# A change to a kernel

A Trainium2 kernel in raw Bass. Each change is traced through the code before it is run; then its result is given, and at the end why.

## The inputs

From the reference program:

~~~python
D_MODEL = 1024
BATCH = 1
SEQ = 512
DEPTH = 2
GRID_W = 64
CTX_LEN = 256
D_FF = 4 * D_MODEL
N_MOD = 6
MLA_HEADS = 8
QK_NOPE = 64
QK_ROPE = 32
QK_DIM = QK_NOPE + QK_ROPE
V_DIM = 64
MLA_WIDTH = MLA_HEADS * V_DIM
Q_LORA = 256
KV_LORA = 128
AXIS_DIM = QK_ROPE // 2
ROPE_THETA = 10000.0
Q_BLOCK = 128
SM_SCALE = 1.0 / math.sqrt(QK_DIM)
CONF_WIDTH = 256
CONF_K = 31
SC_WIDTH = 256
SC_K = 3
MIX_WIDTH = MLA_WIDTH + CONF_WIDTH + SC_WIDTH
Q_END = Q_LORA
KV_START = Q_END
KV_END = KV_START + KV_LORA
ROPE_END = KV_END + QK_ROPE
CONF_END = ROPE_END + 2 * CONF_WIDTH
IN_WIDTH = CONF_END + 3 * SC_WIDTH
EPS = 1e-6
DN_HEADS = 4
DN_DK = 128
DN_DV = 128
DN_CONV = 4
DN_CHUNK = 64
DN_WIDTH = DN_HEADS * DN_DV
POOL_WINDOWS = (2, 4, 8, 16)
POOL_GROUP = 128
POOL_WIDTH = POOL_GROUP * len(POOL_WINDOWS)
SA_HEADS = 4
SA_HEAD_DIM = 128
SA_WIDTH = SA_HEADS * SA_HEAD_DIM
IDX_HEADS = 4
IDX_DIM = 64
TOPK_MAX = 256
NORM_EPS = 1e-6
N_BRANCH = 3
BRANCH_WIDTH = 512
def setup_inputs(seed=0):
    out = dict(first_inputs(seed))
    for name, value in second_inputs(seed + 1).items():
        if name != "x":
            out[name + "_2"] = value
    return out
def setup_inputs(seed=0):
    import zlib
    import numpy as np
    out = dict(_drawn_inputs(seed))
    spreads = {}
    factors = {'g_q': 7.514,
     'conf_dw_b': 5.848,
     'conf_ln_g': 3.876,
     'conf_ln_b': 8.0,
     'norm_g_2': 3.262,
     'gate_b_2': 8.0,
     'dn_onorm_2': 8.0,
     'q_norm_2': 8.0,
     'k_norm_2': 8.0}
    for name, (base, spread) in spreads.items():
        noise = np.random.default_rng([zlib.crc32(name.encode()), seed]).standard_normal(out[name].shape)
        drawn = base * np.exp(spread * noise) if base else spread * noise
        out[name] = jnp.asarray(drawn.astype(out[name].dtype))
    for name, factor in factors.items():
        out[name] = (out[name] * factor).astype(out[name].dtype)
    return out
~~~

## The kernel

This version passes the check below. Parts that the changes do not touch are left out, as marked.

~~~python
import math
from contextlib import ExitStack
from itertools import chain
import numpy as np
import concourse.bass as bass
from concourse import mybir
L = 2
NH, QD = 8, 96
BIG = 1.0e30
SMALL = -3.0e38
MARK = -3.3e38
SM1 = 1.0 / math.sqrt(96.0)
# ... lines 13 to 15 left out
ALU, ACT, AX = mybir.AluOpType, mybir.ActivationFunctionType, mybir.AxisListType
# ... lines 17 to 23 left out
def plan():
# ... lines 25 to 28 left out
    def mix(n):
        i = LAYER[n]
        for key in (("zt",) if n == "c1" else ("cf", "zt", "sc", "sb")):
            for row in (512, 0) if (key, n) == ("cf", "l0") else (0, 512):
                block((key, n), "w_in", (i,), row, 4, IN1[key])
        if n != "c1":
            for h in range(2):
                out.append((("wq", n), "w_q_b", (i,), 0, 2, [(384 * h, 384 * h + 384)]))
        out.append((("wkv", n), "w_kv_b", (i,), 0, 1, [(0, 1024)]))
        if n != "c1":
            for h in range(2):
                for row in (512, 0):
                    block(("wo", n, h), "w_o", (i,), row, 4, [(512 * h, 512 * h + 512)])
# ... lines 42 to 83 left out
    at, out = 0, {}
# ... lines 85 to 92 left out
    at, n = places(CONSTS)
# ... lines 94 to 119 left out
    both = np.concatenate([ar, ac], 1)
# ... lines 121 to 129 left out
        self.h, self.n, self.at, self.total = handle, 0, {}, 0
    def up(self, *events):
        self.n += 1
        for e in events:
            self.at[e] = self.n
        return 1
# ... lines 136 to 143 left out
    def wait_ge(self, sig, event):
        value = event if isinstance(event, int) else sig.at[event]
        if self.met.get(sig, 0) < value:
            self.met[sig] = value
            self.e.wait_ge(sig.h, value)
class Blank:
    def wait_ge(self, *a, **k):
        return self
    def then_inc(self, *a, **k):
        return self
# ... lines 154 to 156 left out
    def wait_ge(self, sig, event):
        return None
def run(steps):
    for _ in steps:
        pass
def weave(main, side, rate, late=0.0, finish=True):
    due, left = -rate * late, True
    for gap in main:
        due += rate if gap is None else 0.0
        n = gap or 0
        while due >= 1.0:
            due -= 1.0
            n += 1
        while left and n:
            left = next(side, "end") != "end"
            n -= 1
        yield gap
    if finish and left:
        run(side)
def beside(main, side, at):
    for n, gap in enumerate(main, 1):
        for _ in range(at.count(n)):
            next(side, None)
        yield gap
    run(side)
def onward(steps, n):
    for _ in range(n):
        next(steps)
    return steps
def then(steps, work, *args):
    yield from steps
    work(*args)
# ... lines 189 to 198 left out
class Ctx:
# ... lines 200 to 202 left out
        self.of = {}
# ... lines 204 to 206 left out
        self.offs, at = [], 0
# ... lines 208 to 225 left out
    def settle(self):
# ... lines 227 to 229 left out
        self.slot = {u: n for n, u in enumerate(self.cut)}
    def fetches(self):
        at = {item: n for n, item in enumerate(self.order)}
        def free(item):
            kind, u = item
            if kind == "x":
                return at[("m", (0, 8))]
            if kind == "const":
                return at[("w", self.of[("sb", "c0")][-1])]
# ... lines 239 to 249 stand in the diff
            if n < 0:
                return -1
            old = self.line[n]
            if self.direct(old):
                return at[("w", old)]
            return at[("w", next(w for w in self.line[max(n - AHEAD, 0):] if not self.direct(w)))]
# ... lines 256 to 267 left out
    def turned_o(self, n):
        W = self.WX[0][self.slot.get(self.of[("wo", n, 0)][2], 0) % NS]
        return [W[:, 0:128], W[:, 128:256]]
    def last_read(self, u, part):
        key, n, h = (*self.units[u][0], 0, 0)[0:3]
        at = self.of[(key, n, h)].index(u) if key == "wo" and h == 0 else 4
        nt = 2 if n == "c0" else 4
        return (n, (NH - 1) * nt + 2 * at + part) if 2 * at + part < nt else None
    def s_of(self, u):
        return self.s_raw[self.pos.get(u, 0) % NR]
    def before_in_slot(self, u):
        n = self.slot[u] - NS
        return self.cut[n] if n >= 0 else None
# ... lines 281 to 289 stand in the diff
        return divmod(old[-1], 12) if old else None
    def bank(self, key):
        return self.BK[self.where[key]]
    def pair(self, key):
        n = self.where[key]
        return self.PS[:, 512 * n:512 * n + 1024]
    def at(self, off, shape, dt=F32):
# ... lines 297 to 310 left out
        self.PS = self.stack.enter_context(self.nc.psum_tensor("ps", [128, 4096], F32))
        self.BK = [self.PS[:, 512 * n:512 * n + 512] for n in range(8)]
        a = self.base
        (self.X,), a = self.row(a, [[128, 4, 1024]])
# ... lines 315 to 330 left out
        self.MROW, mix = self.row(a, [[128, 128]] * 2)
# ... lines 332 to 397 left out
    def head_parts(self, n, h):
        Q, K, b = self.QT[h % 2], self.KT[h % 2], h % 2
        if n == "c0":
# ... lines 401 to 406 stand in the diff
        nt = 2 if n[0] == "c" else 4
        return self.Z8[:, 0:416 * nt].rearrange("p (t n) -> p t n", t=nt)
# ... lines 409 to 427 left out
def pe_program(P, c):
    p = P.e
    loaded, gemm, turned, product = c.s["loaded"], c.s["gemm"], c.s["turned"], c.s["product"]
# ... lines 431 to 438 left out
    def bank(ring, key, *freed, held=False):
        n = next(n for n in ring if n not in kept)
        ring.remove(n)
        ring.append(n)
        if held:
            kept.add(n)
        opened(n, freed)
        c.where[key] = n
        return c.BK[n]
# ... lines 448 to 450 left out
    def pair(ring, key, *freed):
        n = next(n for n in ring if n % 2 == 0 and n + 1 in ring)
        for m in (n, n + 1):
            ring.remove(m)
            ring.append(m)
            opened(m, freed)
        c.where[key] = n
        return c.pair(key)
    def turns(outs, srcs, *events):
        for o, s in zip(outs, srcs):
            last = p.transpose(o, s, ident)
        last.then_inc(turned.h, turned.up(*events))
# ... lines 463 to 493 left out
    def mods(i, lo, hi, ring):
        def turn(g):
            B = bank(ring, ("mt", i, g), (dve, ("mcol", i, g)))
            P.wait_ge(act, ("mrow", i, g))
            p.transpose(B[:, 0:98], c.MROW[g % 2][0:98, :], ident[0:98, 0:98]).then_inc(
                turned.h, turned.up(("mt", i, g)))
# ... lines 500 to 525 left out
        x, nt, scale, shift, scratch, prev, read = prep_of(c, n)
# ... lines 527 to 529 left out
        x, nt, scale, shift, scratch, prev, read = prep_of(c, n)
# ... lines 531 to 540 left out
        B = bank(main, ("rb", n), (act, ("rb", n)))
# ... lines 542 to 559 left out
    def row_of(n, i, m, s):
        Q = pair(main, ("row", n), (act, ("row", n)))
# ... lines 562 to 566 left out
    def attention(n, nk, nt, tail):
        rope = n[0] == "l"
        heads = [6, 7]
        k0s = list(range(0, nk, 4))
        def load_head(h):
            Q = pair(heads, ("head", n, h))
            at = c.where[("head", n, h)]
            free[at], free[at + 1] = ((dve, ("ql", n, h)),), ((dve, ("ktr", n, h, 0)),)
            kept.add(at)
            if h >= 2:
                P.wait_ge(dve, ("kt", n, h - 1))
            turns([Q[0:96, 128 * t:128 * t + 128] for t in range(nt)],
                  [c.QTM[:, t, 96 * h:96 * h + 96] for t in range(nt)], ("qt", n, h))
            turns([Q[0:64, 512 + 128 * j:640 + 128 * j] for j in range(min(4, nk))],
                  [c.KTM[:, j, 64 * h:64 * h + 64] for j in range(min(4, nk))], ("kt", n, h, 0))
        def load_rest(h):
# ... lines 583 to 585 left out
            Q = c.pair(("head", n, h))
# ... lines 587 to 592 left out
            if h == 0:
                for k0 in k0s:
# ... lines 595 to 597 left out
                    turns([R[0:96, 128 * j:128 * j + 128] for j in range(min(4, nk - k0))],
                          [c.KTM[:, k0 + j, 448:544] for j in range(min(4, nk - k0))], ("kt", n, "r", k0))
        def logits(u):
            h, t = divmod(u, nt)
            na, nh = (1, 128 * nk) if nk <= 4 else (2, 64 * nk)
# ... lines 603 to 618 stand in the diff
            h, t = divmod(u, nt)
            Q = c.pair(("u", n, u))
            P.wait_ge(dve, ("v", n, nt - 1))
# ... lines 622 to 624 left out
                    P.wait_ge(dve, ("pT", n, v))
            for j in range(nk):
                for d, PT in enumerate((c.turned_p(n, t), c.PT[(h // 2 * nt + t) % 2])):
# ... lines 628 to 638 stand in the diff
        load_head(0)
        load_rest(0)
        n_u = NH * nt
        for u in range(n_u + 5):
            if u < n_u:
                logits(u)
            if odd(u - 2, nt):
# ... lines 646 to 662 stand in the diff
        if c0:
            src = c.M1
            P.wait_ge(pool, ("m1", n, t))
            P.wait_ge(gemm, ("end", ("sb", n)))
# ... lines 667 to 670 left out
        turns([B[:, 128 * k:128 * k + 128] for k in range(4)], [src[:, 128 * k:128 * k + 128] for k in range(4)],
              ("put", n, c0, t))
    def conv_tail(n, nt, ring):
        for t in range(nt):
# ... lines 675 to 677 left out
            P.wait_ge(dve, ("sb", n, 1))
# ... lines 679 to 684 left out
    def mix(n):
        nt = 2 if n[0] == "c" else 4
# ... lines 687 to 710 left out
        if not short:
# ... lines 712 to 720 left out
            for t in range(nt):
                Q = pair(ring, ("q", n, t), (act, ("q", n, t)))
# ... lines 723 to 734 left out
        for t in range(nt):
            Q = pair(ring, ("kv", n, t), (act, ("k", n, t)), (dve, ("v", n, t)))
# ... lines 737 to 742 left out
    def heads(n):
        nt, nk = (2, 2) if n[0] == "c" else (4, 6)
        tail = conv_tail(n, nt, [6, 7])
        yield from attention(n, nk, nt, tail)
        run(tail)
    def merged(n):
        nt = 2 if n[0] == "c" else 4
# ... lines 750 to 754 left out
        nt = 2 if n[0] == "c" else 4
# ... lines 756 to 759 left out
        i, nt = LAYER[n], 2 if n[1] == "c" else 4
# ... lines 761 to 784 left out
        kn, T, Lm, LT, AT, TT, X = D[0:7]
        q = (i, n)
        B = bank(side, ("d1", q), (dve, ("kn", q)), held=True)
        P.wait_ge(dve, ("silu", i, "va", 3))
        turn4(B, kT, ("d1", q))
        B = bank(side, ("d2", q), (dve, ("qn", q)), held=True)
# ... lines 791 to 793 left out
        B = bank(side, ("d3", q), (act, ("gr", q)), held=True)
# ... lines 795 to 799 left out
        B = bank(side, ("d4", q), (dve, ("vb", q)), held=True)
# ... lines 801 to 803 left out
        B = bank(side, ("d5", q), (act, ("kT", q)), held=True)
        P.wait_ge(dve, ("kn", q))
        turn4(B, kn, ("d5", q))
        B = bank(side, ("d6", q), (act, ("qT", q)), held=True)
# ... lines 808 to 811 left out
        B = bank(side, ("d7", q), (dve, ("L", q)), held=True)
        P.wait_ge(act, ("kT", q))
        mm4(B, kT, kT, ("d7", q))
        B = bank(side, ("d8", q), (dve, ("A", q)), held=True)
# ... lines 816 to 819 left out
        B = bank(side, ("d9", q), (act, ("LT", q)), held=True)
# ... lines 821 to 852 left out
        B = bank(side, ("h1", q), (act, ("u", q)), held=True)
# ... lines 854 to 856 left out
        B = bank(side, ("h2", q), (act, ("w", q)), held=True)
# ... lines 858 to 863 left out
        B = bank(side, ("h3", q), (dve, ("vn", q)), held=True)
# ... lines 865 to 869 left out
        B = bank(side, ("h4", q), (dve, ("on", q)), held=True)
# ... lines 871 to 884 left out
        B = bank(side, ("h6", q), (dve, ("dn", q)), held=True)
# ... lines 886 to 934 left out
        B = c.BK[7]
# ... lines 936 to 1003 left out
        B = bank(side, ("sy", i, t), (dve, ("sy", i, t)))
# ... lines 1005 to 1035 left out
    P.wait_ge(dve, "cleared")
    norm_rows()
    g = onward(prep("c0"), 3)
# ... lines 1039 to 1058 stand in the diff
    run(beside(weave(project("l0"), both(rest, g, 4), 0.45), only(g, 3), (21, 24, 26)))
    run(weave(mlp("mc0", prep("ml0"), 0.8), g, 0.5))
    run(mlp("ml0", prep("c1"), 0.4))
    keys = onward(mix("c1"), 8)
    run(mods(1, 5, 6, main[2:4]))
# ... lines 1064 to 1070 stand in the diff
    run(mods(1, 10, 12, main[2:4]))
    g = onward(prep("ml1"), 5)
    run(weave(mlp("ml1", iter(()), 0.0), g, 0.5))
    for i in range(L):
        run(layer(i))
def odd(u, nt):
    return 0 <= u < NH * nt and u // nt % 2 == 1
# ... lines 1078 to 1097 left out
def act_program(A, c):
    a = A.e
    loaded, inputs, gemm, turned, product = c.s["loaded"], c.s["inputs"], c.s["gemm"], c.s["turned"], c.s["product"]
    w_hi, act, dve, pool = c.s["w_hi"], c.s["act"], c.s["dve"], c.s["pool"]
    upto = [0]
    def cut(u, ahead=AHEAD):
        while upto[0] < len(c.cut) and c.pos[c.cut[upto[0]]] <= c.pos[u] + ahead:
# ... lines 1105 to 1110 left out
            if c.units[w][0][0] == "wo" and w == c.of[c.units[w][0]][2] and c.units[w][0][2] == 0:
                n = c.units[w][0][1]
                A.wait_ge(turned, ("ob", n, NH * (2 if n == "c0" else 4) - 1))
# ... lines 1114 to 1124 left out
    def mods(i, lo, hi):
        for g in range(lo, hi):
            if 12 * i + g >= 2:
                A.wait_ge(turned, ("mt", *divmod(12 * i + g - 2, 12)))
            A.wait_ge(product, ("mod", i, g))
            a.activation(c.MROW[g % 2][0:98, :], c.bank(("mod", i, g))[0:98, 0:128], ACT.Copy).then_inc(
                act.h, act.up(("mrow", i, g)))
            yield
# ... lines 1133 to 1138 left out
        x, nt, scale, shift, scratch, prev, read = prep_of(c, n)
# ... lines 1140 to 1158 left out
    def prep(n, squared=False):
        x, nt, scale, shift, scratch, prev, read = prep_of(c, n)
        T = 128 * nt
        def high(k):
            B = c.bank(("pt", n, k))[:, 0:T]
            A.wait_ge(dve, ("pn", n, k))
            if read and prep_order(n)[0]:
                A.wait_ge(gemm, ("w", c.of[read][prep_order(n).index(k) // 2]))
# ... lines 1167 to 1189 left out
    def row_of(n):
        if n[0] != "m":
            A.wait_ge(product, ("o", n, NH * (2 if n[0] == "c" else 4) - 1))
        A.wait_ge(product, ("row", n))
        a.activation(c.ROW[n][:, :], c.pair(("row", n)), ACT.Copy).then_inc(act.h, act.up(("row", n)))
    def attention(n, nk, nt, tail):
        k0s = list(range(0, nk, 4))
        def load_head(h):
            QH, QL, KH, KL = c.head_parts(n, h)
            Q, w = c.pair(("head", n, h)), 128 * min(4, nk)
            A.wait_ge(turned, ("qt", n, h))
            if h >= 2:
                A.wait_ge(product, ("lg", n, nt * (h - 1) - 1))
            a.activation(QH[:, 0:128 * nt], Q[0:96, 0:128 * nt], ACT.Copy).then_inc(act.h, act.up(("qt", n, h)))
            A.wait_ge(turned, ("kt", n, h, 0))
            a.activation(KH[0:64, 0:w], Q[0:64, 512:512 + w], ACT.Copy).then_inc(act.h, act.up(("kh", n, h, 0)))
        def load_rest(h):
            QH, QL, KH, KL = c.head_parts(n, h)
            Q = c.pair(("head", n, h))
            for k0 in k0s[1:]:
                w = 128 * (nk - k0)
                A.wait_ge(turned, ("kt", n, h, k0))
                a.activation(KH[0:64, 128 * k0:128 * k0 + w], Q[0:64, 0:w], ACT.Copy).then_inc(
                    act.h, act.up(("kh", n, h, k0)))
            if h == 0:
                for k0 in k0s:
                    kn = min(4, nk - k0)
                    A.wait_ge(turned, ("kt", n, "r", k0))
                    a.activation(KH[64:96, 128 * k0:128 * (k0 + kn)],
                                 c.bank(("kr", n, k0))[64:96, 0:128 * kn], ACT.Copy).then_inc(
                        act.h, act.up(("kh", n, "r", k0)))
        def logits(u):
            na, nh = (1, 128 * nk) if nk <= 4 else (2, 64 * nk)
            nm, rs = (c.st[:, 32 + 4 * (u % 3) + j:33 + 4 * (u % 3) + j] for j in (1, 2))
            lg = c.pair(("u", n, u)).rearrange("p (a n) -> p a n", a=2)[:, 0:na, 0:nh]
            A.wait_ge(dve, ("nm", n, u))
            if u >= 2:
                A.wait_ge(turned, ("pT", n, u - 2))
            a.activation(c.PP[u % 2][:, 0:128 * nk].rearrange("p (a n) -> p a n", a=na), lg, ACT.Exp, bias=nm,
                         scale=SM1, accum_out=rs).then_inc(act.h, act.up(("ex", n, u)))
        def turn(u):
            e = min(512, 128 * nk)
            PT, old = turned_p(c, n, u, nt)
            A.wait_ge(turned, ("pT", n, u))
            if old is not None:
                A.wait_ge(product, ("o", n, old))
            a.activation(PT[:, 0:e], c.pair(("u", n, u))[:, 0:e], ACT.Copy).then_inc(act.h, act.up(("pT", n, u)))
        def finish(t):
            A.wait_ge(dve, ("o", n, (NH - 1) * nt + t))
# ... lines 1239 to 1247 left out
        A.wait_ge(gemm, ("end", ("sb", n)))
        load_head(0)
        load_rest(0)
        n_u = NH * nt
# ... lines 1252 to 1274 stand in the diff
        a.activation(c.AH[:, c0:c0 + 4, 128 * t:128 * t + 128],
                     c.bank(("put", n, c0, t)).rearrange("p (c n) -> p c n", c=4), ACT.Copy).then_inc(
            act.h, act.up(("mh", n, c0, t)))
# ... lines 1278 to 1301 left out
    def mix(n):
        i, nt = LAYER[n], 2 if n[0] == "c" else 4
# ... lines 1304 to 1315 left out
        def zt(b):
            A.wait_ge(gemm, (("zt", n), b))
            a.activation(z[:, b, :], c.bank((("zt", n), b))[:, 0:416], ACT.Copy).then_inc(act.h, act.up(("z", n, b)))
        def sc(b):
            if b < 2:
                A.wait_ge(gemm, (("sc", n), b))
                a.activation(c.H2[:, b, 1:1 + T], c.bank((("sc", n), b))[:, 0:T], ACT.Copy).then_inc(
# ... lines 1323 to 1364 left out
        if not short:
            yield from product_gemm(("sb", n), 2, 8, lambda b: None)
            for t in range(nt):
                A.wait_ge(product, ("q", n, t))
                A.wait_ge(dve, ("x", "c0", 1)) if n == "l0" else A.wait_ge(dve, ("krc", "c1")) if n == "l1" else None
                a.activation(c.QTM[:, t, :].rearrange("p (a n) -> p a n", a=2),
                             c.pair(("q", n, t)).rearrange("p (a n) -> p a n", a=2)[:, :, 0:384], ACT.Copy).then_inc(
# ... lines 1372 to 1374 left out
        for t in range(nt):
            A.wait_ge(product, ("kv", n, t))
            a.activation(c.KTM[:, t_off + t, 0:512].rearrange("p (h n) -> p h n", h=8),
                         c.pair(("kv", n, t)).rearrange("p (h n) -> p h n", h=8)[:, :, 0:64], ACT.Copy).then_inc(
# ... lines 1379 to 1381 left out
    def heads(n):
        nt, nk = (2, 2) if n[0] == "c" else (4, 6)
        tail = conv_tail(n, nt)
        yield from attention(n, nk, nt, tail)
        run(tail)
# ... lines 1387 to 1394 left out
    def mlp(n, ahead, rate, sums=iter(())):
        nt = 2 if n[1] == "c" else 4
        def relu(g, h, b):
            def high(b):
# ... lines 1399 to 1402 left out
                a.activation(c.BH[n][:, kk, :], c.bank((("w1", n, g, h), b))[:, 0:128 * nt], ACT.Copy).then_inc(
# ... lines 1404 to 1434 left out
        T, Lm, LT, AT, TT, X = (D[j][:, :, :] for j in range(1, 7))
# ... lines 1436 to 1612 left out
    def attend(i, t):
        nk = 128 * (t + 1)
        for hp in range(2):
            q = (i, t, hp)
            nm, rs = (c.st2[:, 16 + 2 * j:18 + 2 * j] for j in (1, 2))
            yield
            for j in range(2):
                A.wait_ge(dve, ("nm", q))
# ... lines 1621 to 1660 left out
    cut(c.of[("cf", "c0")][0], 0)
    run(mods(0, 1, 2))
    onward(g, 2)
    steps = beside(beside(mix("c0"), g, (1, 2, 3, 9, 11, 13, 15)), mods(0, 4, 5), (48,))
    for n in (2, 3):
# ... lines 1666 to 1680 stand in the diff
    run(beside(weave(project("l0"), both(rest, g, 4), 0.45), only(g, 3), (21, 24, 26)))
    run(weave(mlp("mc0", prep("ml0", True), 0.8, squares("ml0")), g, 0.5))
    run(mlp("ml0", prep("c1", True), 0.4, squares("c1")))
    keys = onward(mix("c1"), 7)
    sums = onward(squares("l1"), 2)
    onward(keys, 1)
    run(mods(1, 5, 6))
    run(sums)
    g = onward(prep("l1", True), 1)
    cut(c.of[("cf", "l1")][0], 1)
# ... lines 1691 to 1697 stand in the diff
    run(mods(1, 10, 12))
    g = onward(prep("ml1"), 5)
    run(weave(mlp("ml1", iter(()), 0.0), g, 0.5))
# ... lines 1701 to 1703 left out
def dve_program(V, c):
    v = V.e
    loaded, inputs, gemm, turned, product = c.s["loaded"], c.s["inputs"], c.s["gemm"], c.s["turned"], c.s["product"]
# ... lines 1707 to 1715 left out
    def mods(i, lo, hi):
        def turn(g):
            at = 4 * mod_group(g)
            V.wait_ge(turned, ("mt", i, g))
            v.tensor_tensor(c.MODS[:, i, at:at + 4, :],
                            c.bank(("mt", i, g))[:, 0:128].rearrange("p (a b) -> p a b", a=4)[:, :, 0:2],
                            c.c1("b_mod", i)[:, at:at + 4].unsqueeze(2).to_broadcast([128, 4, 2]),
                            ALU.add).then_inc(dve.h, dve.up(("mcol", i, g)))
        for g in range(lo, hi):
            if g > lo:
                turn(g - 1)
            yield
        turn(hi - 1)
    def prep(n):
        x, nt, scale, shift, scratch, prev, read = prep_of(c, n)
# ... lines 1731 to 1749 left out
            v.tensor_tensor(c.st[:, 0:4], c.st[:, 0:4], c.st[:, 4:8], ALU.add).then_inc(dve.h, dve.up(("both", n)))
# ... lines 1751 to 1769 left out
    def residual(n, apart=0, late=0):
        nt = 2 if "c" in n else 4
# ... lines 1772 to 1812 left out
    def attention(n, nk, nt, tail):
        k0s = list(range(0, nk, 4))
        def load_head(h):
            QH, QL, KH, KL = c.head_parts(n, h)
            Q, w, T = c.pair(("head", n, h)), 128 * min(4, nk), 128 * nt
            if h >= 2:
                V.wait_ge(product, ("lg", n, nt * (h - 1) - 1))
            V.wait_ge(act, ("qt", n, h))
            v.tensor_tensor(QL[:, 0:T], Q[0:96, 0:T], QH[:, 0:T].bitcast(F32), ALU.subtract).then_inc(
                dve.h, dve.up(("ql", n, h)))
            V.wait_ge(act, ("kh", n, h, 0))
            v.tensor_tensor(KL[0:64, 0:w], Q[0:64, 512:512 + w], KH[0:64, 0:w].bitcast(F32), ALU.subtract).then_inc(
                dve.h, dve.up(("ktr", n, h, 0), ("kt", n, h)))
        def load_rest(h):
            QH, QL, KH, KL = c.head_parts(n, h)
            Q = c.pair(("head", n, h))
# ... lines 1829 to 1833 left out
            if h == 0:
                for k0 in k0s:
                    w, at = 128 * min(4, nk - k0), 128 * k0
                    V.wait_ge(act, ("kh", n, "r", k0))
                    v.tensor_tensor(KL[64:96, at:at + w], c.bank(("kr", n, k0))[64:96, 0:w],
                                    KH[64:96, at:at + w].bitcast(F32), ALU.subtract).then_inc(
                        dve.h, dve.up(("ktr", n, "r", k0), ("kt", n, h)))
            if h == 1:
                _, _, H0, L0 = c.head_parts(n, 0)
                V.wait_ge(dve, ("ktr", n, "r", k0s[-1]))
                v.tensor_copy(KH[64:96, 0:128 * nk], H0[64:96, 0:128 * nk]).then_inc(dve.h, dve.up())
                v.tensor_copy(KL[64:96, 0:128 * nk], L0[64:96, 0:128 * nk]).then_inc(
                    dve.h, dve.up(("kt", n, h)))
        def logits(u):
# ... lines 1848 to 1857 stand in the diff
            V.wait_ge(product, ("o", n, u))
            if m >= 2:
                V.wait_ge(turned, ("ob", n, (m - 2) // nt * 2 * nt + nt + (m - 2) % nt))
            v.tensor_copy(c.turned_o(n)[m % 2], c.pair(("u", n, u))[:, 896:1024]).then_inc(
                dve.h, dve.up(("oc", n, u)))
        def share(u):
            h, t = divmod(u, nt)
            at = 44 + h // 2 % 2 * 8 + 2 * t
            return at, at + h % 2
# ... lines 1867 to 1877 stand in the diff
            src = c.Z8[:, 512 * t:512 * t + 512]
            V.wait_ge(pool, ("ar", n, t))
            v.tensor_scalar(src, src, c.CST[:, t, 14:15], None, ALU.mult).then_inc(dve.h, dve.up(("at", n, t)))
        def turn(u):
            rs, (_, ri) = c.st[:, 34 + 4 * (u % 3):35 + 4 * (u % 3)], share(u)
            V.wait_ge(act, ("ex", n, u))
            if u >= 4 * nt:
                V.wait_ge(dve, ("o", n, u - 4 * nt + (0 if u // nt % 2 else nt)))
            v.reciprocal(c.st[:, ri:ri + 1], rs).then_inc(dve.h, dve.up(("ri", n, u)))
            if nk > 4:
                PT, old = turned_p(c, n, u, nt)
                V.wait_ge(turned, ("pT", n, u))
                if old is not None:
                    V.wait_ge(product, ("o", n, old))
                v.tensor_copy(PT[:, 512:128 * nk], c.pair(("u", n, u))[:, 512:128 * nk]).then_inc(
                    dve.h, dve.up(("pT", n, u)))
        V.wait_ge(act, ("k", n, nt - 1))
        V.wait_ge(gemm, ("end", ("sb", n)))
        load_head(0)
# ... lines 1897 to 1920 stand in the diff
        nt = 2 if n[0] == "c" else 4
        B = c.bank(("put", n, c0, t)).rearrange("p (c n) -> p c n", c=4)
# ... lines 1923 to 1940 left out
    def mix(n):
        i, nt = LAYER[n], 2 if n[0] == "c" else 4
# ... lines 1943 to 1965 left out
        def sc(b):
# ... lines 1967 to 1970 left out
            V.wait_ge(gemm, (("sc", n), b))
# ... lines 1972 to 1980 left out
        def sb(b):
            S = c.S2[:, b, 0:T]
            V.wait_ge(gemm, (("sb", n), b))
            V.wait_ge(dve, ("s2", n, b))
            v.tensor_tensor(S, c.bank((("sb", n), b))[:, 0:T], S, ALU.mult).then_inc(dve.h, dve.up(("sb", n, b)))
        def value(t):
            V.wait_ge(product, ("kv", n, t))
            V.wait_ge(act, ("k", n, t))
            v.tensor_copy(c.VB[:, t_off + t, :].rearrange("p (h n) -> p h n", h=8),
                          c.pair(("kv", n, t)).rearrange("p (h n) -> p h n", h=8)[:, :, 64:128]).then_inc(
# ... lines 1991 to 2028 left out
    def heads(n):
        nt, nk = (2, 2) if n[0] == "c" else (4, 6)
        tail = conv_tail(n, nt)
        yield from attention(n, nk, nt, tail)
        run(tail)
    def project(n):
        nt = 2 if n[0] == "c" else 4
# ... lines 2036 to 2044 left out
        nt = 2 if n[1] == "c" else 4
# ... lines 2046 to 2049 left out
                v.tensor_tensor(c.BL[n][:, kk, :], c.bank((("w1", n, g, h), b))[:, 0:128 * nt],
                                c.BH[n][:, kk, :].bitcast(F32), ALU.subtract).then_inc(
                    dve.h, dve.up(("bl", n, g, kk)))
# ... lines 2053 to 2090 left out
        kn, T, Lm, LT, AT, TT, X = (D[j][:, :, :] for j in range(7))
# ... lines 2092 to 2128 left out
        v.tensor_tensor(X, Lm, mask(lev[:, 0, :]), ALU.mult).then_inc(dve.h, dve.up(("l0", q)))
# ... lines 2130 to 2345 left out
    def normed(i, key, TM):
        rac, ras = (c.con(w).rearrange("p (t n) -> p t n", t=4) for w in ("rac", "ras"))
        g = c.r2({"kc": "k_norm_2", "qc": "q_norm_2"}[key], i).unsqueeze(1).to_broadcast([128, 4, 128])
        def heads(b):
            return TM[:, b, :].rearrange("p (h n) -> p h n", h=4)
        def scaled(b):
            V.wait_ge(pool, ("nr", i, key, b))
            v.tensor_tensor(heads(b), heads(b), bc(c.st[:, 16 + 4 * b:20 + 4 * b]), ALU.mult).then_inc(
                dve.h, dve.up(("nx", i, key, b)))
            V.wait_ge(dve, ("nx", i, key, b))
            v.tensor_tensor(heads(b), heads(b), g, ALU.mult).then_inc(dve.h, dve.up(("ng", i, key, b)))
# ... lines 2357 to 2363 left out
        for b in range(4):
            ss, rr = c.st[:, 4 * b:4 * b + 4], c.st[:, 16 + 4 * b:20 + 4 * b]
            V.wait_ge(act, ("sq", i, key, b))
            v.tensor_reduce(ss, c.SQ[:, :].rearrange("p (h n) -> p h n", h=4), AX.X, ALU.add).then_inc(
                dve.h, dve.up(("sq", i, key, b)))
            V.wait_ge(dve, ("sq", i, key, b))
            v.tensor_scalar(rr, ss, 1.0 / 128, 1e-6, ALU.mult, ALU.add).then_inc(dve.h, dve.up(("nm", i, key, b)))
# ... lines 2371 to 2403 left out
    def attend(i, t):
        nk, cs, bias = 128 * (t + 1), slice(128 * t, 128 * t + 128), c.SEL[t] if t else c.con("cb")
        for hp in range(2):
            q = (i, t, hp)
            mx, nm, rs, ri = (c.st2[:, 16 + 2 * j:18 + 2 * j] for j in range(4))
# ... lines 2409 to 2417 left out
            v.tensor_reduce(mx, c.P2[:, :, 0:nk], AX.X, ALU.max).then_inc(dve.h, dve.up(("mx", q)))
            V.wait_ge(dve, ("mx", q))
            v.tensor_scalar(nm, mx, -SM2, None, ALU.mult).then_inc(dve.h, dve.up(("nm", q)))
# ... lines 2421 to 2476 left out
    steps = beside(beside(mix("c0"), g, (1, 2, 3, 9, 11, 13, 15)), mods(0, 4, 5), (48,))
    for n in (2, 3):
# ... lines 2479 to 2498 stand in the diff
    run(weave(mlp("mc0", prep("ml0"), 0.8), chain(g, residual("l0", 2, 14)), 0.6))
    run(residual("mc0"))
    run(mlp("ml0", prep("c1"), 0.4))
    run(residual("ml0"))
    keys = onward(mix("c1"), 8)
    run(mods(1, 5, 6))
# ... lines 2505 to 2511 stand in the diff
    run(mods(1, 10, 12))
    g = onward(prep("ml1"), 5)
    run(weave(mlp("ml1", iter(()), 0.0), g, 0.5))
    run(residual("ml1"))
    for i in range(L):
        run(layer(i))
def pool_program(G, c):
    g = e = G.e
    loaded, inputs, gemm, turned, product = c.s["loaded"], c.s["inputs"], c.s["gemm"], c.s["turned"], c.s["product"]
# ... lines 2521 to 2548 left out
    def mods(i, lo, hi):
        def turn(g):
            m = g // 6
            if g % 6 in (0, 2):
                h = g % 6 // 2
                sa, at = c.SA1[:, i, m, 4 * h:4 * h + 4, :], 24 * m + 8 + 4 * h
                gp = c.c1(("g_pre_mix", "g_pre_mlp")[m], i)[:, 4 * h:4 * h + 4].unsqueeze(2).to_broadcast([128, 4, 2])
                G.wait_ge(dve, ("mcol", i, g))
                e.tensor_scalar(sa, c.MODS[:, i, at:at + 4, :], 1.0, None, ALU.add).then_inc(
                    pool.h, pool.up(("sa1", i, m, h)))
                G.wait_ge(pool, ("sa1", i, m, h))
                e.tensor_tensor(sa, sa, gp, ALU.mult).then_inc(pool.h, pool.up(("sa", i, m, h)))
            if g % 6 == 5:
                gp = c.c1(("g_post_mix", "g_post_mlp")[m], i).unsqueeze(2).to_broadcast([128, 8, 2])
                G.wait_ge(dve, ("mcol", i, g))
                e.tensor_tensor(c.GP[:, i, m, :, :], c.MODS[:, i, 24 * m + 16:24 * m + 24, :], gp, ALU.mult).then_inc(
                    pool.h, pool.up(("gp", i, m)))
        for g in range(lo, hi):
            if g > lo:
                turn(g - 1)
            yield
        turn(hi - 1)
    def prep(n):
        x, nt, scale, shift, scratch, prev, read = prep_of(c, n)
# ... lines 2573 to 2581 left out
    def residual(n):
        nt = 2 if "c" in n else 4
        G.wait_ge(dve, ("rmean", n))
        root(c.rs[:, 8:8 + nt], ("rr", n))
# ... lines 2586 to 2589 left out
    def attention(n, nk, nt, tail):
# ... lines 2591 to 2594 left out
        n_u = NH * nt
# ... lines 2596 to 2633 left out
    def mix(n):
        nt = 2 if n[0] == "c" else 4
# ... lines 2636 to 2676 left out
    def heads(n):
        nt, nk = (2, 2) if n[0] == "c" else (4, 6)
        tail = conv_tail(n, nt)
        yield from attention(n, nk, nt, tail)
        run(tail)
    def project(n):
        nt = 2 if n[0] == "c" else 4
# ... lines 2684 to 2686 left out
        nt = 2 if n[1] == "c" else 4
# ... lines 2688 to 2698 left out
    def chunk(i, n, D, turn_of):
        kn, T, Lm, LT, AT, TT, X = (D[j][:, :, :] for j in range(7))
# ... lines 2701 to 2718 left out
        G.wait_ge(dve, ("l0", q))
# ... lines 2720 to 2778 left out
    def normed(i, key):
        for b in range(4):
            G.wait_ge(dve, ("nm", i, key, b))
# ... lines 2782 to 2814 left out
    steps = onward(prep("c0"), 3)
    run(mods(0, 0, 1))
    cut(c.of[("cf", "c0")][0], 0)
    run(mods(0, 1, 2))
    onward(steps, 2)
    first = beside(beside(mix("c0"), steps, (1, 2, 3, 9, 11, 13, 15)), mods(0, 4, 5), (48,))
    for n in (2, 3):
# ... lines 2822 to 2836 stand in the diff
    run(weave(mlp("mc0", prep("ml0"), 0.8), then(steps, residual, "l0"), 0.6))
    residual("mc0")
    run(mlp("ml0", prep("c1"), 0.4))
    residual("ml0")
    keys = onward(mix("c1"), 8)
    run(mods(1, 5, 6))
    steps = onward(prep("l1"), 1)
    cut(c.of[("cf", "l1")][0], 1)
# ... lines 2845 to 2851 stand in the diff
    run(mods(1, 10, 12))
    steps = onward(prep("ml1"), 5)
    run(weave(mlp("ml1", iter(()), 0.0), steps, 0.5))
    residual("ml1")
    for i in range(L):
        run(layer(i))
def sp_program(S, c):
    s = S.e
    loaded, ctx, inputs = c.s["loaded"], c.s["ctx"], c.s["inputs"]
    gemm, turned, product, out = c.s["gemm"], c.s["turned"], c.s["product"], c.s["out"]
# ... lines 2862 to 2873 left out
    def fetch_mod(i, g, qs=(0, 1, 2, 3)):
        if (i, g) == (0, 6):
            S.wait_ge(gemm, ("end", ("sb", "c0")))
        if c.mod_before(i, g) is not None:
# ... lines 2878 to 2884 stand in the diff
        if i == 1 and g == 11:
            S.wait_ge(turned, ("put", "l1", 0, 3))
        for q in qs:
# ... lines 2888 to 2912 left out
    to = src["out"].rearrange("b (t p) d -> p (b t) d", p=128)
    for h in range(2):
        for b in range(4):
            S.wait_ge(dve, ("x", "d1", h, b))
            s.dma_start(to[:, b, 512 * h:512 * h + 512], c.X[:, b, 512 * h:512 * h + 512]).then_inc(
# ... lines 2918 to 2930 left out
        for n, (steps, eng) in enumerate(engines):
# ... lines 2932 to 2936 left out
        for steps, eng in engines:
# ... lines 2938 to 2969 left out
def kernel(**inputs):
# ... lines 2971 to 2974 left out
    args = [nc.dram_tensor(k, v.shape, mybir.dt.from_np(v.dtype), kind="ExternalInput").ap()
            for k, v in arrays.items()]
    args.append(nc.dram_tensor("out_0", (1, 512, 1024), mybir.dt.float32, kind="ExternalOutput").ap())
# ... lines 2978 to 2980 left out
~~~

## The check

Each version is built for the chip and then run in the instruction-level simulator with its race detector on. The run must end, and the outputs must be finite and agree with the reference within bounds. A version can fail by a data race, a semaphore race, a deadlock, NaN or inf, wrong values, a read of memory that it has not written, or a refusal by the build. The simulator fills memory that was never written with NaN and refuses most reads of bytes that still belong to an earlier tile.

## Change 1, to the kernel above

~~~diff
--- before.py
+++ after.py
@@ -239,11 +239,11 @@
             if kind == "m":
                 *u, q = u
                 u = tuple(u)
-                if u in ((0, 4), (0, 5)):
-                    return at[("w", self.of[("zt" if u[1] == 4 else "sc", "c0")][q])]
+                if u == (0, 4):
+                    return at[("w", self.of[("sc", "c0")][q])]
                 old = self.mod_before(*u)
                 n = -1 if old is None else at[("m", old)]
-                least = {(0, 6): ("sb", "c0"), (0, 10): ("sb", "l0"), (1, 5): ("w1", "ml0", 3, 0),
+                least = {(0, 6): ("sb", "c0"), (0, 5): ("wkv", "c0"), (1, 1): ("sb", "l0"), (1, 5): ("w1", "ml0", 3, 0),
                          (1, 6): ("w2", "ml0", 3, 1), (1, 11): ("wo", "l1", 0)}.get(u)
                 return max(n, at[("w", self.of[least][-1])]) if least else n
             n = self.pos[u] - NR
@@ -281,9 +281,9 @@
     def mod_slots(self, i, g):
         return [4 * self.mod_set(12 * i + g) + q for q in range(4)]
     def mod_set(self, n):
-        if n < 9:
-            return (0, 1, 2, 3, 0, 2, 4, 0, 2)[n]
-        return {10: 4, 17: 3, 23: 1}.get(n, 0)
+        if n < 13:
+            return (0, 1, 2, 3, 0, 2, 4, 0, 2, 4, 0, 4, 0)[n]
+        return {13: 4, 17: 3, 23: 1}.get(n, 0)
     def mod_before(self, i, g):
         n = 12 * i + g
         old = [m for m in range(n) if self.mod_set(m) == self.mod_set(n)]
@@ -401,6 +401,8 @@
             return Q[:, 0:256], Q[:, 256:512], K[:, 0:256], K[:, 256:512]
         low = self.AL[0:96, 0:3, :].rearrange("p k n -> p (k n)")
         return Q, self.AH[0:96, b, :], K, low[:, 768 * b:768 * b + 768]
+    def turned_back(self, n, u, nt):
+        return self.pair(("u", n, u + 3))[:, 384:512] if u + 3 < NH * nt else self.bank(("ob", n, u))[:, 0:128]
     def latent(self, n):
         if n == "c1":
             return self.QTM[:, :, :].rearrange("p t n -> p (t n)")[:, 0:832].rearrange("p (t n) -> p t n", t=2)
@@ -603,16 +605,21 @@
             QH, QL, KH, KL = c.head_parts(n, h)
             Q = pair([2 * (u % 3), 2 * (u % 3) + 1], ("u", n, u), (act, ("pT", n, u)),
                      *([(dve, ("pT", n, u))] if nk > 4 else []), *([(dve, ("oc", n, u))] if h % 2 else []))
+            if odd(u - 3, nt):
+                P.wait_ge(dve, ("oc", n, u - 3))
+                turns([Q[:, 384:512]], [turned_out(u - 3)], ("ob", n, u - 3))
             P.wait_ge(dve, ("ql", n, h))
             P.wait_ge(dve, ("kt", n, h))
-            for m, (qp, kp) in enumerate(((QH, KH), (QH, KL), (QL, KH))):
-                for j in range(na):
-                    last = p.matmul(Q[:, 512 * j:512 * j + nh], qp[:, 128 * t:128 * t + 128],
-                                    kp[:, nh * j:nh * j + nh], start=m == 0, stop=m == 2)
-            last.then_inc(product.h, product.up(("lg", n, u)))
+            for j in range(na):
+                for part, (qp, kp) in enumerate(((QH, KH), (QH, KL), (QL, KH))):
+                    m = p.matmul(Q[:, 512 * j:512 * j + nh], qp[:, 128 * t:128 * t + 128],
+                                 kp[:, nh * j:nh * j + nh], start=part == 0, stop=part == 2)
+                m.then_inc(product.h, product.up(("lg", n, u, j), *([("lg", n, u)] if j == na - 1 else [])))
         def turn(u):
             Q = c.pair(("u", n, u))
             P.wait_ge(act, ("ex", n, u))
+            if odd(u - 3, nt):
+                P.wait_ge(dve, ("o", n, u - 3))
             turns([Q[:, 128 * j:128 * j + 128] for j in range(nk)],
                   [c.PP[u % 2][:, 128 * j:128 * j + 128] for j in range(nk)], ("pT", n, u))
         def valued(u):
@@ -628,11 +635,13 @@
                     m = p.matmul(Q[64 * d:64 * d + 64, 896:1024], c.VB[:, j, 64 * (h - 1 + d):64 * (h + d)],
                                  PT[:, 128 * j:128 * j + 128], start=j == 0, stop=j == nk - 1)
             m.then_inc(product.h, product.up(("o", n, u)))
+        def turned_out(u):
+            h, t = divmod(u, nt)
+            return c.turned_o(n)[(h // 2 * nt + t) % 2]
         def back(u):
-            h, t = divmod(u, nt)
             B = bank(heads, ("ob", n, u), (dve, ("o", n, u)))
             P.wait_ge(dve, ("oc", n, u))
-            turns([B[:, 0:128]], [c.turned_o(n)[(h // 2 * nt + t) % 2]], ("ob", n, u))
+            turns([B[:, 0:128]], [turned_out(u)], ("ob", n, u))
         P.wait_ge(act, ("k", n, nt - 1))
         if rope:
             P.wait_ge(dve, ("qr", n, nt - 1))
@@ -646,17 +655,17 @@
                 valued(u - 2)
             if u % nt == 2 and u // nt + 1 < NH:
                 load_rest(u // nt + 1)
-            if odd(u - 3, nt):
+            if u >= n_u and odd(u - 3, nt):
                 back(u - 3)
             if 1 <= u <= n_u:
                 turn(u - 1)
             if u >= n_u - nt + 5:
                 put(n, 0, u - 5 - n_u + nt, heads)
-            if u % nt == 1 and u // nt + 1 < NH:
+            next(tail, None)
+            if u % nt == 0 and u // nt + 1 < NH:
                 load_head(u // nt + 1)
                 if nt == 2:
                     load_rest(u // nt + 1)
-            next(tail, None)
             yield
     def put(n, c0, t, ring):
         B = bank(ring, ("put", n, c0, t), (dve, ("ml", n, c0, t)))
@@ -1039,20 +1048,19 @@
     run(mods(0, 0, 1, [0, 1]))
     onward(g, 2)
     run(mods(0, 1, 2, [2, 3]))
-    steps = beside(beside(mix("c0"), g, (1, 2, 3, 9, 11, 13, 15)), mods(0, 4, 5, [2, 6]), (48,))
+    steps = beside(beside(mix("c0"), g, (1, 2, 3, 9, 11, 13, 15)), mods(0, 4, 5, [6, 2]), (48,))
     for n in (2, 3):
         onward(steps, 4)
         run(mods(0, n, n + 1, [c.where[("pt", "c0", k)] for k in (2, 3)]))
     run(steps)
-    rest = onward(weave(heads("c0"), mods(0, 5, 9, [6, 7]), 0.25, -1.0), 2 * NH + 2)
+    rest = onward(beside(heads("c0"), mods(0, 5, 12, [6, 7]), (2, 4, 6, 8, 10, 12, 14)), 2 * NH + 2)
     row_of("c0", 0, 0, 1)
     next(rest)
     g = prep("l0")
     run(beside(weave(project("c0"), both(rest, g, 4), 1.0), only(g, 3), (11, 14, 15)))
-    run(beside(weave(mix("l0"), g, 0.5), mods(0, 9, 10, [2, 6]), (56,)))
-    run(mods(0, 10, 11, [2, 3]))
-    groups = chain(mods(0, 11, 12, [6, 7]), mods(1, 0, 5, [6, 7]))
-    rest = onward(beside(heads("l0"), groups, (3, 8, 13, 18, 23, 28)), 4 * NH + 2)
+    run(beside(weave(mix("l0"), g, 0.5), mods(1, 0, 1, [2, 6]), (56,)))
+    run(mods(1, 1, 2, [2, 3]))
+    rest = onward(beside(heads("l0"), mods(1, 2, 5, [6, 7]), (4, 12, 20)), 4 * NH + 2)
     row_of("l0", 0, 0, 0)
     next(rest)
     g = prep("mc0")
@@ -1064,7 +1072,7 @@
     g = onward(prep("l1"), 5)
     run(beside(weave(mix("l1"), g, 0.5), keys, (20, 36, 56, 56)))
     run(mods(1, 6, 7, [2, 3]))
-    rest = onward(beside(heads("l1"), mods(1, 7, 10, [6, 7]), (4, 9, 14)), 4 * NH + 2)
+    rest = onward(beside(heads("l1"), mods(1, 7, 10, [6, 7]), (4, 12, 20)), 4 * NH + 2)
     row_of("l1", 1, 0, 0)
     next(rest)
     run(weave(project("l1"), rest, 0.4))
@@ -1252,23 +1260,23 @@
         for u in range(n_u + 5):
             if u < n_u:
                 logits(u)
+            if 1 <= u <= n_u:
+                turn(u - 1)
             if u % nt == 2 and u // nt + 1 < NH:
                 load_rest(u // nt + 1)
-            if 1 <= u <= n_u:
-                turn(u - 1)
             if u >= n_u - nt + 5:
                 put(n, 0, u - 5 - n_u + nt)
+            next(tail, None)
             if n_u - nt + 3 <= u < n_u + 3:
                 finish(u - 3 - n_u + nt)
             if u == n_u:
                 cut(c.of[("wq", n)][1])
             if u == n_u + 1:
                 cut(*c.of[("wkv", n)])
-            if u % nt == 1 and u // nt + 1 < NH:
+            if u % nt == 0 and u // nt + 1 < NH:
                 load_head(u // nt + 1)
                 if nt == 2:
                     load_rest(u // nt + 1)
-            next(tail, None)
             yield
     def put(n, c0, t):
         A.wait_ge(dve, ("pg", n, c0, t))
@@ -1666,15 +1674,14 @@
         onward(steps, 4)
         run(mods(0, n, n + 1))
     run(steps)
-    rest = onward(weave(heads("c0"), mods(0, 5, 9), 0.25, -1.0), 2 * NH + 2)
+    rest = onward(beside(heads("c0"), mods(0, 5, 12), (2, 4, 6, 8, 10, 12, 14)), 2 * NH + 2)
     row_of("c0")
     next(rest)
     g = prep("l0")
     run(beside(weave(project("c0"), both(rest, g, 4), 1.0), only(g, 3), (11, 14, 15)))
-    run(beside(weave(mix("l0"), g, 0.5), mods(0, 9, 10), (56,)))
-    run(mods(0, 10, 11))
-    groups = chain(mods(0, 11, 12), mods(1, 0, 5))
-    rest = onward(beside(heads("l0"), groups, (3, 8, 13, 18, 23, 28)), 4 * NH + 2)
+    run(beside(weave(mix("l0"), g, 0.5), mods(1, 0, 1), (56,)))
+    run(mods(1, 1, 2))
+    rest = onward(beside(heads("l0"), mods(1, 2, 5), (4, 12, 20)), 4 * NH + 2)
     row_of("l0")
     next(rest)
     g = prep("mc0")
@@ -1691,7 +1698,7 @@
     onward(g, 4)
     run(beside(weave(mix("l1"), g, 0.5), keys, (20, 36, 56, 56)))
     run(mods(1, 6, 7))
-    rest = onward(beside(heads("l1"), mods(1, 7, 10), (4, 9, 14)), 4 * NH + 2)
+    rest = onward(beside(heads("l1"), mods(1, 7, 10), (4, 12, 20)), 4 * NH + 2)
     row_of("l1")
     next(rest)
     run(weave(project("l1"), rest, 0.4))
@@ -1848,10 +1855,14 @@
             na, nh = (1, 128 * nk) if nk <= 4 else (2, 64 * nk)
             mx, nm = (c.st[:, 32 + 4 * (u % 3) + j:33 + 4 * (u % 3) + j] for j in (0, 1))
             lg = c.pair(("u", n, u)).rearrange("p (a n) -> p a n", a=2)[:, 0:na, 0:nh]
-            V.wait_ge(product, ("lg", n, u))
-            v.tensor_reduce(mx, lg, AX.XY, ALU.max).then_inc(dve.h, dve.up(("mx", n, u)))
+            for j, to in enumerate((nm, mx)[2 - na:]):
+                V.wait_ge(product, ("lg", n, u, j))
+                v.tensor_reduce(to, lg[:, j, :], AX.X, ALU.max).then_inc(dve.h, dve.up(("mx", n, u)))
             V.wait_ge(dve, ("mx", n, u))
-            v.tensor_scalar(nm, mx, -SM1, None, ALU.mult).then_inc(dve.h, dve.up(("nm", n, u)))
+            if na == 2:
+                v.tensor_scalar(nm, mx, nm, -SM1, ALU.max, ALU.mult).then_inc(dve.h, dve.up(("nm", n, u)))
+            else:
+                v.tensor_scalar(nm, mx, -SM1, None, ALU.mult).then_inc(dve.h, dve.up(("nm", n, u)))
         def valued(u):
             h, t = divmod(u, nt)
             m = h // 2 * nt + t
@@ -1867,11 +1878,13 @@
         def back(u):
             h, t = divmod(u, nt)
             at, _ = share(u)
+            if u + 3 < NH * nt:
+                V.wait_ge(act, ("ex", n, u + 3))
             V.wait_ge(turned, ("ob", n, u))
             V.wait_ge(dve, ("ri", n, u))
             to = 512 * t + 64 * (h - 1)
             v.tensor_tensor(c.Z8[:, to:to + 128].rearrange("p (a n) -> p a n", a=2),
-                            c.bank(("ob", n, u))[:, 0:128].rearrange("p (a n) -> p a n", a=2),
+                            c.turned_back(n, u, nt).rearrange("p (a n) -> p a n", a=2),
                             c.st[:, at:at + 2].unsqueeze(2).to_broadcast([128, 2, 64]), ALU.mult).then_inc(
                 dve.h, dve.up(("o", n, u)))
         def finish(t):
@@ -1897,24 +1910,26 @@
         load_rest(0)
         n_u = NH * nt
         for u in range(n_u + 5):
+            if u <= n_u and odd(u - 4, nt):
+                back(u - 4)
             if u < n_u:
                 logits(u)
             if odd(u - 2, nt):
                 valued(u - 2)
-            if u % nt == 2 and u // nt + 1 < NH:
+            if nt > 2 and u % nt == 3 and u // nt + 1 < NH:
                 load_rest(u // nt + 1)
-            if odd(u - 3, nt):
+            if u >= n_u and odd(u - 3, nt):
                 back(u - 3)
             if 1 <= u <= n_u:
                 turn(u - 1)
+            if u % nt == 1 and u // nt + 1 < NH:
+                load_head(u // nt + 1)
+                if nt == 2:
+                    load_rest(u // nt + 1)
             if u >= n_u - nt + 5:
                 put(n, 0, u - 5 - n_u + nt)
             if n_u - nt + 4 <= u < n_u + 4:
                 finish(u - 4 - n_u + nt)
-            if u % nt == 1 and u // nt + 1 < NH:
-                load_head(u // nt + 1)
-                if nt == 2:
-                    load_rest(u // nt + 1)
             next(tail, None)
             yield
     def put(n, c0, t):
@@ -2479,20 +2494,19 @@
         onward(steps, 4)
         run(mods(0, n, n + 1))
     run(steps)
-    rest = onward(weave(heads("c0"), mods(0, 5, 9), 0.25, -1.0), 2 * NH + 2)
+    rest = onward(beside(heads("c0"), mods(0, 5, 12), (2, 4, 6, 8, 10, 12, 14)), 2 * NH + 2)
     next(rest)
     V.wait_ge(inputs, 64)
     g = prep("l0")
     run(beside(weave(project("c0"), both(rest, g, 4), 1.0), only(g, 3), (11, 14, 15)))
-    run(beside(weave(mix("l0"), chain(g, residual("c0", 1)), 0.6), mods(0, 9, 10), (56,)))
+    run(beside(weave(mix("l0"), chain(g, residual("c0", 1)), 0.6), mods(1, 0, 1), (56,)))
     for i in range(L):
         v.tensor_scalar(c.hgb[:, i, :], c.c2("gate_b_2", i), 0.5, None, ALU.mult).then_inc(dve.h, dve.up("hgb"))
         for name in ("conv_w_2", "dn_onorm_2", "pool_scale_2"):
             w = c.c2(name, i)
             v.tensor_scalar(w, w, 0.5, None, ALU.mult).then_inc(dve.h, dve.up(("half", name, i)))
-    run(mods(0, 10, 11))
-    groups = chain(mods(0, 11, 12), mods(1, 0, 5))
-    rest = onward(beside(heads("l0"), groups, (3, 8, 13, 18, 23, 28)), 4 * NH + 2)
+    run(mods(1, 1, 2))
+    rest = onward(beside(heads("l0"), mods(1, 2, 5), (4, 12, 20)), 4 * NH + 2)
     next(rest)
     g = prep("mc0")
     run(beside(weave(project("l0"), both(rest, g, 4), 0.45), only(g, 3), (21, 24, 26)))
@@ -2505,7 +2519,7 @@
     g = onward(prep("l1"), 5)
     run(beside(weave(mix("l1"), g, 0.5), keys, (20, 36, 56, 56)))
     run(mods(1, 6, 7))
-    rest = onward(beside(heads("l1"), mods(1, 7, 10), (4, 9, 14)), 4 * NH + 2)
+    rest = onward(beside(heads("l1"), mods(1, 7, 10), (4, 12, 20)), 4 * NH + 2)
     next(rest)
     run(weave(project("l1"), rest, 0.4))
     run(residual("l1"))
@@ -2822,15 +2836,14 @@
         onward(first, 4)
         run(mods(0, n, n + 1))
     run(first)
-    rest = onward(weave(heads("c0"), mods(0, 5, 9), 0.25, -1.0), 2 * NH + 2)
+    rest = onward(beside(heads("c0"), mods(0, 5, 12), (2, 4, 6, 8, 10, 12, 14)), 2 * NH + 2)
     next(rest)
     G.wait_ge(inputs, 64)
     steps = prep("l0")
     run(beside(weave(project("c0"), both(rest, steps, 4), 1.0), only(steps, 3), (11, 14, 15)))
-    run(beside(weave(mix("l0"), then(steps, residual, "c0"), 0.6), mods(0, 9, 10), (56,)))
-    run(mods(0, 10, 11))
-    groups = chain(mods(0, 11, 12), mods(1, 0, 5))
-    rest = onward(beside(heads("l0"), groups, (3, 8, 13, 18, 23, 28)), 4 * NH + 2)
+    run(beside(weave(mix("l0"), then(steps, residual, "c0"), 0.6), mods(1, 0, 1), (56,)))
+    run(mods(1, 1, 2))
+    rest = onward(beside(heads("l0"), mods(1, 2, 5), (4, 12, 20)), 4 * NH + 2)
     next(rest)
     steps = prep("mc0")
     run(beside(weave(project("l0"), both(rest, steps, 4), 0.45), only(steps, 3), (21, 24, 26)))
@@ -2845,7 +2858,7 @@
     onward(steps, 4)
     run(beside(weave(mix("l1"), steps, 0.5), keys, (20, 36, 56, 56)))
     run(mods(1, 6, 7))
-    rest = onward(beside(heads("l1"), mods(1, 7, 10), (4, 9, 14)), 4 * NH + 2)
+    rest = onward(beside(heads("l1"), mods(1, 7, 10), (4, 12, 20)), 4 * NH + 2)
     next(rest)
     run(weave(project("l1"), rest, 0.4))
     residual("l1")
@@ -2878,7 +2891,7 @@
             S.wait_ge(product, ("mod", *c.mod_before(i, g)))
         if i == 1 and g >= 6:
             S.wait_ge(gemm, ("end", ("w2", "ml0", 3, 1)))
-        if (i, g) == (0, 10):
+        if (i, g) == (1, 1):
             S.wait_ge(gemm, ("end", ("sb", "l0")))
         if i == 1 and g == 5:
             S.wait_ge(dve, ("x", "l0", 3))
~~~

### Trace

1. Hunks in order.
- `free`: (0,4) follows ("sc","c0"); `least` gains (0,5) and (1,1), drops (0,10).
- `mod_set`: new weight sets for groups 9, 10, 11 and 13.
- `turned_back`: PSUM columns 384:512 of pair u+3, or the "ob" bank for the last units.
- PE `logits`: adds the transpose ("ob",u-3) into `Q[:, 384:512]`; j becomes the outer loop; event ("lg",n,u,j). PE `turn` waits (dve,"o",u-3).
- PE loop: `back` only for u>=n_u; `load_head` at u%nt==0, after the tail step.
- Schedules on PE, ACT, DVE, Pool: mods 5..11 beside c0, (1,0) and (1,1) around mix l0, positions (4,12,20); ring [6,2].
- ACT loop: `turn` before `load_rest`; `load_head` at u%nt==0.
- DVE `logits`: one reduce per bank, max with pointer scalar `nm`.
- DVE `back`: waits ("ex",u+3), reads `turned_back`. DVE loop: `back(u-4)` first, `load_rest` at u%nt==3.
- SP `fetch_mod`: the ("sb","l0") wait moves to (1,1).

2. Does the new transpose overlap other data in the pair? For nk=6, na=2 and nh=384: logits fill 0:384 and 512:896, the valued output fills 896:1024. For nk=2 logits fill 0:256. Columns 384:512 are free until `turn(u)`, whose transposes cover 0:768 for nk=6, and that `turn` now waits (dve,"o",u-3), the reader. `pair` opens the banks before the transpose. The Trainium skill, PSUM page, states that a first matmul clears written-bits and not data, so `start=part == 0` leaves the transposed block readable. With j outer, each group of three matmuls runs whole in its own bank. The layout holds.

3. Can two engines meet in one bank? DVE reduces bank 0 after ("lg",u,0) while PE writes bank 1: different banks. ACT's Exp waits ("nm",u), after both reduces. DVE `back(u)` reads bank 0 of pair u+3 after ("ex",u+3) and ("ob",u); PE `turn(u+3)` waits ("o",u), and ACT's copy waits ("pT"). The chain orders all three engines.

4. Is every odd unit turned back once? nt=4, n_u=32: PE does ob(v) in `logits` for v<=28 and in `back` at u=32,33,34 for v=29,30,31. DVE does `back(u-4)` for u<=32 (v<=28) and `back(u-3)` for 29..31. nt=2, n_u=16: odd units are 2,3,6,7,10,11,14,15; v<=11 go through pairs, 14 and 15 through banks at u=17,18. This agrees with `u + 3 < NH * nt`.

5. Do the loop waits close a cycle? PE `logits(u)` needs oc(u-3), from DVE iteration u-1, fed by PE `valued` of iteration u-1. DVE `back(u-4)` at iteration u needs ex(u-1), from ACT iteration u-1. PE `turn(u-1)` at iteration u needs o(u-4), the first DVE item of iteration u. DVE `valued(v)` waits ob of m-2: for nt=2, v=6, m=2 gives unit 2, issued in PE `logits(5)`; for nt=4, v=6, m=2 gives unit 4, issued in `logits(7)`, while `valued(6)` sits at iteration 8. All point backward.

6. `st` columns. `nm` is now written by the first reduce; its earlier reader ex(u-3) was waited on by DVE `turn(u-3)`. `V.wait_ge(dve, ("mx", n, u))` resolves to the last increment under that name, the second reduce, before the `tensor_scalar` reads both. `nm` as output and pointer scalar is one [128,1] element per partition, fp32, same quadrant. The `ri` overwrite waits o(u-4nt+...), long issued. `rs` for slot u%3 is rewritten by ex(u+3) after nm(u+3), which follows the reciprocal on DVE with a DVE wait in between.

7. Head loads now happen one iteration earlier on PE and ACT. For nt=4, ACT `load_head(h)` at u=4(h-1) waits lg(4(h-1)-1), the last logits of head h-2, which reads the same `QT[h % 2]`. PE's `("kt", n, h - 1)` wait comes from DVE `load_rest(h-1)` at iteration 4(h-2)+3, one before. PE `load_rest` at u%4==2 follows DVE `load_head` at u%4==1; its body is left out. For nt=2, PE loads head h at u=2(h-1), DVE at 2(h-1)+1, and `logits(2h)` needs it one iteration later. No conflict in Q or K.

8. Banks 6 and 7 are shared by heads, mods and the conv tail. `beside` runs a side step after iteration n-1. For nt=4 the steps follow u=3, 11, 19, after the head pair was consumed at u%4 in 1..3. For nt=2 they follow u=1,3,...,13. PE: `load_head` at u=2, mods(g=6) with turn(5) after u=3, `load_head` at u=4. The mods banks depend on (dve,"ql"/"ktr") from DVE iteration 3, which precedes DVE's own mods step. `load_head` at u=4 opens the pair against mcol(5) from that DVE step, which needs only PE's mt(5). That is acyclic.

9. The tail step. PE runs `next(tail)` before `load_head` in iteration u; ACT matches this. DVE runs its tail step last, after `load_head` only on u%nt==1. At u=0 PE puts a tail block in bank 6 or 7, freed by (act,"m1"), then `load_head(1)` opens both banks and needs that event. DVE's tail step of iteration 0 comes after `logits(0)` and only yields; ACT's "m1" is issued in ACT iteration 0 before its `load_head`. At u=1, DVE `load_head(1)` precedes DVE's tail step. Whether `kept` is released in time and at which steps the tail yields work lies in lines left out.

10. Mod weight sets. Sequence for n=0..13: 0,1,2,3,0,2,4,0,2,4,0,4,0,4; 14..16 use 0. Each fetch waits ("mod", mod_before). Group 9 reuses set 4 after 6, 11 after 9, 13 after 11. Previously set 4 served 6 and 10; the ("sb","l0") wait moves with the post-mix group to (1,1), and 9 and 11 now use set 4 during c0 attention, after the ("sb","c0") wait at (0,6) that SP has already passed. What set 4 aliases is left out. Group (0,5) falls to `mod_before` = (0,2) with least ("wkv","c0"), and is used after u=1, later than the kv products. Ordering keys (0,8) for "x" persists.

11. Pool and consumers. Groups move earlier, so "sa" and "gp" for layer 0 are ready sooner. `MODS[:, 1]` and `SA1[:, 1]` are separate slices. All four engines use identical positions. At the end of c0, the final turn(11) runs only when `rest` is exhausted inside `project("c0")`; the earlier code had the same shape with turn(8), and mods (0,11) is first needed at the mlp. Bank ("mod",0,11) is freed by ACT at its step, so puts in 6/7 are not blocked.

12. Weighing. The printed lines show no fault. The riskiest new access is the DVE read of `[:, 384:512]` in a live logits bank, closed by `V.wait_ge(act, ("ex", n, u + 3))` before it and `P.wait_ge(dve, ("o", n, u - 3))` after it. Residual risk lies in the set-4 alias and the bank bookkeeping, both left out, as a race or a deadlock. The forecast is a pass.

Verdict before the run: it passes the check (chance of passing: 62 in 100).

### Result

The version passed the check. It also gave the right result on a Trainium2 chip.

## Why change 1 passed

A near version failed with a data race:

~~~text
PsumBankConflict: PSUM bank conflict (core 0): Activation READ(ps) and the earlier DVE READ(ps) both use PSUM bank 4, partitions 0-31, and nothing orders them: the earlier instruction is DVE instruction #133 and engine Activation is only synchronized with DVE instructions through #131.
Prior Instruction I-20988 : DVE TensorTensor wait:S[s_turned]>=32 out=[dt.float32@t55_103_set:[[2048, 128], [1, 128]]] in=[dt.float32@ps_set+2432:[[4096, 128], [1, 128]], dt.float32@t27_75_set+44:[[64, 128], [1, 2], [0, 64]]] op=AluOpType.mult  update:S[s_dve]++1
[cut]
~~~

From that version to this one:

~~~diff
--- before.py
+++ after.py
@@ -1267,4 +1267,5 @@
             if u >= n_u - nt + 5:
                 put(n, 0, u - 5 - n_u + nt)
+            next(tail, None)
             if n_u - nt + 3 <= u < n_u + 3:
                 finish(u - 3 - n_u + nt)
@@ -1273,5 +1274,4 @@
             if u == n_u + 1:
                 cut(*c.of[("wkv", n)])
-            next(tail, None)
             if u % nt == 0 and u // nt + 1 < NH:
                 load_head(u // nt + 1)
@@ -1879,4 +1879,6 @@
             h, t = divmod(u, nt)
             at, _ = share(u)
+            if u + 3 < NH * nt:
+                V.wait_ge(act, ("ex", n, u + 3))
             V.wait_ge(turned, ("ob", n, u))
             V.wait_ge(dve, ("ri", n, u))
@@ -1909,4 +1911,6 @@
         n_u = NH * nt
         for u in range(n_u + 5):
+            if u <= n_u and odd(u - 4, nt):
+                back(u - 4)
             if u < n_u:
                 logits(u)
@@ -1915,5 +1919,5 @@
             if nt > 2 and u % nt == 3 and u // nt + 1 < NH:
                 load_rest(u // nt + 1)
-            if odd(u - 3, nt):
+            if u >= n_u and odd(u - 3, nt):
                 back(u - 3)
             if 1 <= u <= n_u:
~~~

The riskiest new access is the DVE read of `turned_back`, columns 384:512 of pair u+3. That block sits in the first bank of a pair whose logits ACT's Exp also reads. The Trainium skill, PSUM page, states the rule: two engines on one bank and quadrant at once collide, reads against reads and disjoint columns included.

The near version shows this. The message names a DVE TensorTensor multiply reading `ps_set+2432`. That offset is 4 × 512 + 384, so it is bank 4, column 384, the read in `back`. It waited on `s_turned`, and nothing ordered it with an Activation read of bank 4. The Activation instruction is cut from the message, but the numbers identify it. Bank 4, `st` column 44 and an output with no offset give `back(2)` of c0, reading the pair of unit 5. In DVE iteration 5 the near version issues ("nm", n, 5), then `valued(3)`, then `back(2)`, which matches #131 and #133. The Exp of unit 5 waits on ("nm", n, 5) and on no later DVE event.

In the passing version `V.wait_ge(act, ("ex", n, u + 3))` puts the DVE read after the Exp. `back(u - 4)` moves the call to the top of the next iteration. On the far side, PE `turn` waits `(dve, ("o", n, u - 3))` before its transposes write that bank, and ACT's copy waits ("pT", n, u). PE, ACT and DVE therefore take the bank in turn. Units with `u + 3 >= NH * nt` keep the separate "ob" bank.

The trace in hindsight. Step 3 decided it, naming the ("ex", u+3) wait that the near version lacked. Step 11 holds a false statement, "the earlier code had the same shape with turn(8)": the old `weave(..., 0.25, -1.0)` took side steps at steps 3, 7, 11, 15 and 19 of `rest`, so on DVE and Pool turn(8) ran in the `next(rest)` before `project("c0")`, not when `rest` was exhausted. The verdict did not rest on it. Steps 7, 9 and 10 rested on left-out lines: PE `load_rest`, the release of `kept`, and what set 4 aliases. The pass settles these: no race or deadlock was reported.

To carry over. When a change parks a result in spare columns of a PSUM bank that another engine still reads, list every engine's access to that bank and find a semaphore between each pair of accesses by two engines on one quadrant; disjoint columns and read against read do not exempt it.
